# A change to a kernel

A Trainium2 kernel in Tile. Each change is traced through the code before it is run; then its result is given, and at the end why.

## The inputs

From the reference program:

~~~python
D_MODEL = 2048
BATCH = 1
SEQ = 256
DEPTH = 1
Q_BLOCK = 128
ROPE_THETA = 10000.0
NORM_EPS = 1e-6
MLA_HEADS = 8
MLA_NOPE_DIM = 128
MLA_ROPE_DIM = 64
MLA_V_DIM = 128
MLA_Q_LORA = 512
MLA_KV_LORA = 256
MLA_OUT = MLA_HEADS * MLA_V_DIM
DIFF_HEADS = 4
DIFF_HEAD_DIM = 128
DIFF_V_DIM = 2 * DIFF_HEAD_DIM
DIFF_W = DIFF_HEADS * 2 * DIFF_HEAD_DIM
DIFF_OUT = DIFF_HEADS * DIFF_V_DIM
MIX_WIDTH = MLA_OUT + DIFF_OUT
IN_SPLITS = (MLA_Q_LORA, MLA_KV_LORA, MLA_ROPE_DIM, DIFF_W, DIFF_W, DIFF_W)
IN_WIDTH = sum(IN_SPLITS)
MEM_TOKENS = 256
X_HEADS = 4
X_HEAD_DIM = 128
X_WIDTH = X_HEADS * X_HEAD_DIM
FFN_HIDDEN = int(math.ceil(8 * D_MODEL / 3 / 256) * 256)
kernel_name = "hybrid_mla_diffattn_parallel_heads_encoder"
_drawn_inputs = setup_inputs
def setup_inputs(seed: int = 0) -> dict:
    key = jax.random.key(seed)
    ks = iter(jax.random.split(key, 40))
    def dense(shape):
        return jax.random.normal(next(ks), shape, jnp.float32) * (shape[-2] ** -0.5)
    def gain(n):
        return 1.0 + 0.02 * jax.random.normal(next(ks), (DEPTH, n), jnp.float32)
    x = jax.random.normal(next(ks), (BATCH, SEQ, D_MODEL), jnp.float32)
    mem = jax.random.normal(next(ks), (BATCH, MEM_TOKENS, D_MODEL), jnp.float32)
    offsets = jax.random.randint(next(ks), (BATCH, 1), 0, 1024, dtype=jnp.int32)
    positions = jnp.arange(SEQ, dtype=jnp.int32)[None, :] + offsets
    return {
        "x": x,
        "mem": mem,
        "positions": positions,
        "g_mix": gain(D_MODEL),
        "w_in": dense((DEPTH, D_MODEL, IN_WIDTH)),
        "g_q_lat": gain(MLA_Q_LORA),
        "w_uq": dense((DEPTH, MLA_Q_LORA, MLA_HEADS * (MLA_NOPE_DIM + MLA_ROPE_DIM))),
        "g_kv_lat": gain(MLA_KV_LORA),
        "w_ukv": dense((DEPTH, MLA_KV_LORA, MLA_HEADS * (MLA_NOPE_DIM + MLA_V_DIM))),
        "lambda_q1": 0.1 * jax.random.normal(next(ks), (DEPTH, DIFF_HEAD_DIM), jnp.float32),
        "lambda_k1": 0.1 * jax.random.normal(next(ks), (DEPTH, DIFF_HEAD_DIM), jnp.float32),
        "lambda_q2": 0.1 * jax.random.normal(next(ks), (DEPTH, DIFF_HEAD_DIM), jnp.float32),
        "lambda_k2": 0.1 * jax.random.normal(next(ks), (DEPTH, DIFF_HEAD_DIM), jnp.float32),
        "g_diff_sub": gain(DIFF_V_DIM),
        "w_out": dense((DEPTH, MIX_WIDTH, D_MODEL)),
        "g_xattn": gain(D_MODEL),
        "g_mem": gain(D_MODEL),
        "w_xq": dense((DEPTH, D_MODEL, X_WIDTH)),
        "w_xk": dense((DEPTH, D_MODEL, X_WIDTH)),
        "w_xv": dense((DEPTH, D_MODEL, X_WIDTH)),
        "w_xo": dense((DEPTH, X_WIDTH, D_MODEL)),
        "g_ffn": gain(D_MODEL),
        "w_gate": dense((DEPTH, D_MODEL, FFN_HIDDEN)),
        "w_up": dense((DEPTH, D_MODEL, FFN_HIDDEN)),
        "w_down": dense((DEPTH, FFN_HIDDEN, D_MODEL)),
        "g_final": 1.0 + 0.02 * jax.random.normal(next(ks), (D_MODEL,), jnp.float32),
    }
def setup_inputs(seed=0):
    import zlib
    import numpy as np
    out = dict(_drawn_inputs(seed))
    spreads = {}
    factors = {'g_mix': 2.87,
     'g_q_lat': 8.0,
     'g_kv_lat': 8.0,
     'lambda_q1': 2.891,
     'g_diff_sub': 4.916,
     'g_xattn': 8.0,
     'g_mem': 8.0,
     'g_ffn': 4.186,
     'g_final': 2.716}
    for name, (base, spread) in spreads.items():
        noise = np.random.default_rng([zlib.crc32(name.encode()), seed]).standard_normal(out[name].shape)
        drawn = base * np.exp(spread * noise) if base else spread * noise
        out[name] = __import__('jax').numpy.asarray(drawn.astype(out[name].dtype))
    for name, factor in factors.items():
        out[name] = (out[name] * factor).astype(out[name].dtype)
    return out
~~~

## The kernel

This version passes the check below. Parts that the changes do not touch are left out, as marked.

~~~python
import math
from contextlib import ExitStack
import numpy as np
import concourse.bass as bass
import concourse.tile as tile
from concourse import mybir
from concourse.masks import make_identity
from concourse._compat import with_exitstack
F32 = mybir.dt.float32
F32R = mybir.dt.float32r
BF16 = mybir.dt.bfloat16
I32 = mybir.dt.int32
AF = mybir.ActivationFunctionType
ALU = mybir.AluOpType
AX = mybir.AxisListType
P = 128
S = 256
NT = S // P
D = 2048
KT = D // P
NH = 8
DN = 128
DR = 64
QL = 512
KVL = 256
DH = 4
DD = 128
DV = 256
XH = 4
XD = 128
FF = 5632
NFC = FF // 512
NPC = (FF - 512) // 1024
GU_KINDS = "PPWPWPWP"
G_ORDER, U_ORDER = (0, 1, 2, 3, 4, 5, 6, 7), (0, 2, 1, 4, 3, 6, 5, 7)
OUT_KINDS, OUT_ORDERS = ("PPPPWWPP", "PPPPWWWP"), ((0, 1, 2, 3, 4, 6, 5, 7), (0, 1, 2, 4, 3, 5, 7, 6))
DN_KINDS = "PP" + "PPWW" + ("PPWW" + "PPPW") * (NPC // 2)
DN_LAST = DN_KINDS[:-8] + "P" * 8
PLAIN, SUMS = ((0, 0), (0, 1), (1, 0), (1, 1)), ((0, 1), (0, 0), (1, 1), (1, 0))
EPS = 1e-6
LAMBDA_INIT = 0.8 - 0.6 * math.exp(-0.3 * 0)
RMAGIC = 12582912.0
class Split:
    def __init__(self, h, l):
        self.h, self.l = h, l
    def __getitem__(self, idx):
        return Split(self.h[idx], self.l[idx])
def turn_constants(n=5):
    from fractions import Fraction
    pi = Fraction(314159265358979323846264338327950288419716939937510582097494459, 10**62)
    left = 1 / (2 * pi)
    parts = []
    for _ in range(n):
        e = math.floor(math.log2(abs(float(left))))
        q = Fraction(2) ** (e - 11)
        v = round(left / q) * q
        parts.append(float(v))
        left -= v
    return parts
@with_exitstack
def encoder_block(ctx: ExitStack, tc: tile.TileContext, a, out):
    nc = tc.nc
    PS = bass.MemoryType.PSUM
    const = ctx.enter_context(tc.tile_pool(name="const", bufs=1))
    wp = ctx.enter_context(tc.tile_pool(name="wp", bufs=3))
    act = ctx.enter_context(tc.tile_pool(name="act", bufs=24))
    sb = ctx.enter_context(tc.tile_pool(name="sb", bufs=2))
    small = ctx.enter_context(tc.tile_pool(name="small", bufs=4))
    pacc = ctx.enter_context(tc.tile_pool(name="pacc", bufs=4, space=PS))
    pps = ctx.enter_context(tc.tile_pool(name="pps", bufs=4, space=PS))
    attention = ExitStack()
    early = attention.enter_context(tc.tile_pool(name="early", bufs=1))
    tables = ExitStack()
    tp = tables.enter_context(tc.tile_pool(name="tp", bufs=1))
    def mm(o, l, r, start, stop):
        nc.tensor.matmul(o, l.h, r.h, start=start, stop=False)
        nc.tensor.matmul(o, l.h, r.l, start=False, stop=False)
        nc.tensor.matmul(o, l.l, r.h, start=False, stop=stop)
    last_split, last_cast = [None], [None]
    def split_into(dst, src, scale=None, by_vector=False):
        if scale is None:
            last_cast[0] = nc.scalar.copy(out=dst.h, in_=src).ins
            last_split[0] = nc.vector.tensor_tensor(out=dst.l, in0=src, in1=dst.h.bitcast(F32), op=ALU.subtract).ins
        else:
            if by_vector:
                nc.vector.tensor_scalar(out=dst.h, in0=src, scalar1=scale, scalar2=None, op0=ALU.mult)
            else:
                nc.scalar.activation(dst.h, src, AF.Copy, scale=scale)
            nc.vector.scalar_tensor_tensor(
                out=dst.l, in0=src, scalar=scale, in1=dst.h.bitcast(F32), op0=ALU.mult, op1=ALU.subtract
            )
    def act_tile(shape=(P, 4, S), name="act"):
        return Split(
            act.tile(list(shape), F32R, name=name + "_h", tag="act"),
            act.tile(list(shape), F32R, name=name + "_l", tag="act"),
        )
    def weights(src, fine=False, pool=None, before_k=None, cut=None, raw=None):
        nk, ncols = src.shape[1:]
        begun = raw is not None
        if not begun:
            raw = wp.tile([P, 2048], F32, name="wraw", tag="wraw", bufs=3)
        raw = raw[:, :nk * ncols].rearrange("p (k c) -> p k c", k=nk)
# ... lines 103 to 111 left out
        for k in range(0, nk, step):
# ... lines 113 to 115 left out
            else:
                w = [wp.tile([P, 1024], F32R, name=x, tag=x, bufs=4)[:, :n * ncols].rearrange("p (k c) -> p k c", k=n)
# ... lines 118 to 126 left out
        return ks
    def project(actT, pieces, before=None, fine=0):
        accs = [acc_tile() for _ in range(NT)]
        ncols = pieces[0].shape[2]
        nk = sum(src.shape[1] for src in pieces)
        kt = 0
        for i, src in enumerate(pieces):
            if before is not None:
                before(i)
            for w in weights(src, i < fine):
                x = actT(kt)
                for tt in range(NT):
                    mm(accs[tt][:, :ncols], x[tt] if isinstance(x, tuple) else x[:, tt * P:(tt + 1) * P], w,
                       start=kt == 0, stop=kt == nk - 1)
                kt += 1
        return accs
    nat_pool = [early, 7]
    def nat(name):
        pool, bufs = nat_pool
        return pool.tile([P, 512], F32, name=name, tag="nat", bufs=bufs)
    banks = [(pacc, "acc"), (pps, "ps")]
    def acc_tile(name="acc"):
        pool, tag = banks[0]
        return pool.tile([P, 512], F32, name=name, tag=tag)
    def ps_tile(name):
        pool, tag = banks[1]
        return pool.tile([P, 512], F32, name=name, tag=tag)
    def rstd_of(ms, eps, name):
        cols = ms.shape[-1]
        r = small.tile([P, cols], F32, name=name, tag=name, bufs=2)
        nc.vector.tensor_scalar(out=r, in0=ms, scalar1=eps, scalar2=None, op0=ALU.add)
        nc.gpsimd.tensor_tensor(out=r, in0=r, in1=mhalf[:, :cols], op=ALU.pow)
        return r
    def meansq(src, dst, cols, n):
        junk = sb.tile([P, 512], BF16, name="junk", tag="junk", bufs=1)
        nc.scalar.activation(junk[:, :cols], src, AF.Square, scale=n ** -0.5, accum_out=dst)
    sum_pool = []
    def pair_raw(src):
        raw = wp.tile([P, 2048], F32, name="wraw", tag="wraw", bufs=3)
        raw = raw.rearrange("p (b c) -> p b c", b=4)
        tc.keep_in_program_order(nc.sync.dma_start(out=raw, in_=src))
        return raw
    def w_tile(n=2, pool=None):
        pool, tags, bufs = (wp, ("wh", "wl"), 4) if pool is None else (pool, ("wh2", "wl2"), 1)
        return Split(*[pool.tile([P, 1024], F32R, name=x, tag=x, bufs=bufs)[:, :n * 512].rearrange(
            "p (b c) -> p b c", b=n) for x in tags])
    def split_blocks(src, pool=None):
        w = w_tile(src.shape[1], pool)
        split_into(w, src)
        return w
    class Pair:
        def __init__(self, plain=None, forms=None):
            self.plain, self.forms = plain, forms
        def at(self, k, tt):
            return self.plain[:, k, tt * P:(tt + 1) * P] if self.forms is None else self.forms[:, 2 * tt + k, :]
    def summed_pair(a0, a1, in_psum=False):
        f = act_tile((P, 8, P), name="forms")
        s = nat("sums").rearrange("p (n t) -> p n t", n=4)
        a21 = a1[:, 0, :]
        if in_psum:
            a21 = nat("a21")[:, :P]
            nc.scalar.copy(out=a21, in_=a1[:, 0, :])
        nc.vector.tensor_tensor(out=s[:, 0, :], in0=a21, in1=a1[:, 1, :], op=ALU.subtract)
        nc.vector.tensor_tensor(out=s[:, 1, :], in0=a0[:, 0, :], in1=s[:, 0, :], op=ALU.subtract)
        nc.vector.tensor_tensor(out=s[:, 2, :], in0=a0[:, 0, :], in1=a21, op=ALU.subtract)
        nc.vector.tensor_tensor(out=s[:, 3, :], in0=a0[:, 1, :], in1=s[:, 1, :], op=ALU.subtract)
        split_into(f[:, 0:2, :], a0)
        split_into(f[:, 2:4, :], a1)
        split_into(f[:, 4:8, :], s)
        return Pair(forms=f)
    def wide_project(pairs, src, order, kinds, leave, join, closed=(0, 1), before=None):
        accs = [[acc_tile() for _ in range(2)] for _ in range(NT)]
        used = [[False] * 2 for _ in range(NT)]
        summed = [i for i in order if kinds[i] == "W"]
        plain = [i for i in order if i not in summed]
        Q = {}
        for n, i in enumerate(order):
            stop = n == len(order) - 1
            if before is not None:
                before(n)
            raw = pair_raw(src[i])
            if i not in summed:
                w = [split_blocks(raw[:, 2 * k:2 * k + 2, :]) for k in range(2)]
                for tt in range(NT):
                    for oc in range(2):
                        for k in range(2):
                            ends = stop or i == plain[-1] and tt == oc == 1
                            mm(accs[tt][oc], pairs[i].at(k, tt), w[k][:, oc, :], not used[tt][oc],
                               ends and k == 1 and oc in closed)
                            used[tt][oc] = True
                continue
            if i == summed[0]:
                Q = {q: ps_tile(f"q{q}") for q in (1, 5, 7, 6)}
            b11 = split_blocks(raw[:, 1:3, :])
            if sum_pool:
                t = sum_pool[0].tile([P, 4, 512], F32, name="tsum", tag="tsum", bufs=1)
                nc.vector.tensor_tensor(out=t[:, 0:2, :], in0=raw[:, 1:3, :],
                                        in1=raw[:, 0:1, :].to_broadcast([P, 2, 512]), op=ALU.add)
                t13 = split_blocks(t[:, 0:2, :])
                b21 = split_blocks(raw[:, 3:4, :])
                nc.vector.tensor_tensor(out=t[:, 2, :], in0=t[:, 0, :], in1=raw[:, 2, :], op=ALU.add)
                nc.vector.tensor_tensor(out=t[:, 3, :], in0=t[:, 2, :], in1=raw[:, 3, :], op=ALU.add)
                t24 = split_blocks(t[:, 2:4, :], sum_pool[0])
            else:
                b21 = split_blocks(raw[:, 3:4, :])
                t = [soft.tile([P, 512], F32, name="tsum", tag="e", bufs=4) for _ in range(4)]
                t13, t24 = [], []
                for n, (x, y) in enumerate(((raw[:, 1, :], raw[:, 0, :]), (raw[:, 2, :], raw[:, 0, :]),
                                            (t[0], raw[:, 2, :]), (t[2], raw[:, 3, :]))):
                    nc.vector.tensor_tensor(out=t[n], in0=x, in1=y, op=ALU.add)
                    if n < 2:
                        w = Split(*[wp.tile([P, 1024], F32R, name=x, tag=x, bufs=4)[:, :512] for x in ("wh", "wl")])
                    else:
                        w = Split(*[soft.tile([P, 512], F32R, name=x, tag=x, bufs=2) for x in ("pT_h", "pT_l")])
                    split_into(w, t[n])
                    (t13 if n < 2 else t24).append(w)
            own = i == summed[0], i == summed[-1]
            t1, t3, t2, t4 = [t[:, j, :] for t in (t13, t24) for j in range(2)] if sum_pool else t13 + t24
            A11, A12, A21, A22, S5, S6, S7, S3 = [pairs[i].forms[:, n, :] for n in range(8)]
            mm(Q[1], A11, b11[:, 0, :], *own)
            mm(accs[0][1], S3, b11[:, 1, :], False, stop)
            mm(Q[5], S5, t1, *own)
            mm(Q[7], S7, t3, *own)
            mm(accs[0][0], A12, b21[:, 0, :], False, stop)
            mm(Q[6], S6, t2, *own)
            mm(accs[1][0], A22, t4, False, stop)
            if i == summed[-1]:
                leave(Q)
        for tt in range(NT):
            for oc in closed:
                join(tt, oc, accs[tt][oc])
        banks.reverse()
        return accs
    def wide_result(pairs, src, order, kinds):
        res = []
        def leave(Q):
            res[:] = [act.tile([P, 2, 512], F32, name=f"res{tt}", tag="act") for tt in range(NT)]
            q1, x, v, y = res[0][:, 0, :], res[0][:, 1, :], res[1][:, 0, :], res[1][:, 1, :]
            nc.scalar.copy(out=q1, in_=Q[1])
            nc.vector.tensor_tensor(out=v, in0=Q[6], in1=q1, op=ALU.subtract)
            nc.vector.tensor_tensor(out=x, in0=Q[5], in1=v, op=ALU.add)
            nc.vector.tensor_tensor(out=v, in0=v, in1=Q[7], op=ALU.subtract)
            nc.vector.tensor_tensor(out=y, in0=Q[5], in1=v, op=ALU.add)
        def join(tt, oc, acc):
            r = res[tt][:, oc, :]
            nc.vector.tensor_tensor(out=r, in0=acc, in1=r, op=ALU.subtract if (tt, oc) == (1, 0) else ALU.add)
        wide_project(pairs, src, order, kinds, leave, join)
        return res
    def wide_add(pairs, src, order, kinds, oc0, done=None, closed=(0, 1), before=None):
        def x(tt, oc):
            return x_res[tt][:, (oc0 + oc) * 512:(oc0 + oc + 1) * 512]
        def leave(Q):
            v, u = nat("v"), nat("u")
            nc.scalar.copy(out=u, in_=Q[1])
            nc.vector.tensor_tensor(out=v, in0=Q[6], in1=u, op=ALU.subtract)
            nc.vector.tensor_tensor(out=x(0, 0), in0=x(0, 0), in1=Q[1], op=ALU.add)
            nc.vector.tensor_tensor(out=u, in0=Q[5], in1=v, op=ALU.add)
            nc.vector.tensor_tensor(out=v, in0=v, in1=Q[7], op=ALU.subtract)
            nc.vector.tensor_tensor(out=x(1, 1), in0=x(1, 1), in1=Q[5], op=ALU.add)
            nc.vector.tensor_tensor(out=x(0, 1), in0=x(0, 1), in1=u, op=ALU.add)
            nc.vector.tensor_tensor(out=x(1, 0), in0=x(1, 0), in1=v, op=ALU.subtract)
            nc.vector.tensor_tensor(out=x(1, 1), in0=x(1, 1), in1=v, op=ALU.add)
        def join(tt, oc, acc):
            nc.vector.tensor_tensor(out=x(tt, oc), in0=x(tt, oc), in1=acc, op=ALU.add)
            if done is not None:
                done(tt, oc0 + oc)
        return wide_project(pairs, src, order, kinds, leave, join, closed, before)
    LAT = KVL + DR
    lat_raw = wp.tile([P, 2048], F32, name="wraw", tag="wraw", bufs=3)
# ... lines 296 to 299 left out
    first = small.tile([P, 25], F32, name="first", bufs=1)[:, :1]
    nc.scalar.copy(out=first, in_=warm[:, :1])
    warm = warm.bitcast(BF16)
    wps = pps.tile([P, 512], F32, name="wps", tag="ps")
    for n in [512] * 8 + [256] * 3:
        nc.tensor.matmul(wps[:, :n], warm[:, :P], warm[:, :n], start=True, stop=True)
    gains = const.tile([P, 74], F32, name="gains")
    g_mix, g_q, g_kv = gains[:, 0:16], gains[:, 16:20], gains[:, 20:22]
    g_x, g_m, g_f = gains[:, 22:38], gains[:, 38:54], gains[:, 54:70]
    NF = DR // 2 + DD // 2
    posi = early.tile([P, NT], I32, name="posi")
    invf = early.tile([P, NF], F32, name="invf")
    ident = const.tile([P, P], F32, name="ident")
    make_identity(nc, ident)
    mhalf = const.tile([P, 8], F32, name="mhalf")
    nc.gpsimd.memset(mhalf, -0.5)
    class Transposed:
        def __init__(self, src, g, name, first=None):
            self.src, self.g, self.name, self.pieces, self.first = src, g, name, [], first
        def load(self, i, k=0, n=4):
            if k == 0:
                self.pieces.append(act_tile(name=self.name))
            t = self.pieces[i]
            raw = act.tile([P, 4, S], F32, name="xraw", tag="act")
            tc.keep_in_program_order(nc.sync.dma_start(out=raw[:, :n, :], in_=self.src[i, :, k:k + n, :]))
            if i == k == 0 and self.first is not None:
                self.first()
            for j in range(n):
                kt = 4 * i + k + j
                split_into(t[:, k + j, :], raw[:, j, :], self.g[:, kt:kt + 1], self.first is not None and kt == 0)
        def load_one(self, kt):
            self.load(kt // 4, kt % 4, 1)
        def __call__(self, kt):
            return self.pieces[kt // 4][:, kt % 4, :]
    x_res = [const.tile([P, D], F32, name=f"xres{tt}") for tt in range(NT)]
    xss = small.tile([P, NT, 4], F32, name="xss", tag="xss", bufs=1)
# ... lines 336 to 340 left out
    for i in range(8):
# ... lines 342 to 350 left out
        for k, w in enumerate(weights(a["w_in_lat"][i], one_by_one,
                                      before_k=lambda k: one_by_one and x0T.load_one(2 * i + k),
                                      cut=QL if i == 0 else None, raw=lat_raw if i == 0 else None)):
            xk = x0T(2 * i + k)
            for tt in range(NT):
                x = xk[:, tt * P:(tt + 1) * P]
                mm(acc_q[tt], x, w[:, :QL], i + k == 0, i == 7 and k == 1)
                mm(acc_kv[tt][:, :LAT], x, w[:, QL:], i + k == 0, i == 7 and k == 1)
    posf = early.tile([P, NT], F32, name="posf")
    nc.gpsimd.tensor_copy(out=posf, in_=posi)
    ang = tp.tile([P, NT, NF], F32, name="ang")
    for tt in range(NT):
        nc.gpsimd.tensor_scalar(out=ang[:, tt, :], in0=invf, scalar1=posf[:, tt:tt + 1], scalar2=None, op0=ALU.mult)
    a1r = tp.tile([P, NT, NF], F32R, name="a1r")
    nc.gpsimd.tensor_copy(out=a1r, in_=ang)
    a1 = a1r.bitcast(F32)
    a2 = tp.tile([P, NT, NF], F32, name="a2")
    nc.gpsimd.tensor_tensor(out=a2, in0=ang, in1=a1, op=ALU.subtract)
    turns = tp.tile([P, NT, NF], F32, name="turns")
    prod = tp.tile([P, NT, NF], F32, name="prod")
    def less_whole(dst, src):
        nc.gpsimd.tensor_scalar(out=ang, in0=src, scalar1=RMAGIC, scalar2=-RMAGIC, op0=ALU.add, op1=ALU.add)
        nc.gpsimd.tensor_tensor(out=dst, in0=src, in1=ang, op=ALU.subtract)
    cs = turn_constants()
    terms = [(a1, cs[4]), (a2, cs[3]), (a1, cs[3]), (a2, cs[2]), (a1, cs[2]), (a2, cs[1]), (a1, cs[1]), (a2, cs[0]),
             (a1, cs[0])]
    for n, (part, c) in enumerate(terms):
        dst = turns if n == 0 else prod
        nc.gpsimd.tensor_scalar(out=dst, in0=part, scalar1=c, scalar2=None, op0=ALU.mult)
        if n >= 4:
            less_whole(prod, prod)
        if n:
            nc.gpsimd.tensor_tensor(out=turns, in0=turns, in1=prod, op=ALU.add)
    less_whole(turns, turns)
    nc.gpsimd.tensor_scalar(out=prod, in0=turns, scalar1=0.25, scalar2=None, op0=ALU.add)
    less_whole(prod, prod)
    def rope(dst, src, c_t, s_t, heads, half):
        n = heads * 2 * half
        sv = src.rearrange("p (g t f) -> p g t f", g=heads, t=2)
        dv = dst.rearrange("p (g t f) -> p g t f", g=heads, t=2)
        tmp = nat("ropetmp")
        tv = tmp[:, :n].rearrange("p (g t f) -> p g t f", g=heads, t=2)
        for h in range(2):
            nc.vector.tensor_tensor(out=tv[:, :, h, :], in0=sv[:, :, 1 - h, :],
                                    in1=s_t[:, h, :].unsqueeze(1).to_broadcast([P, heads, half]), op=ALU.mult)
            nc.vector.tensor_tensor(out=dv[:, :, h, :], in0=sv[:, :, h, :],
                                    in1=c_t[:, h, :].unsqueeze(1).to_broadcast([P, heads, half]), op=ALU.mult)
        nc.vector.tensor_tensor(out=dst, in0=dst, in1=tmp[:, :n], op=ALU.add)
    def transposed(dst, src, tt, n, gain=None, raw=None):
        pt = ps_tile("pt")
        for j in range(n):
            nc.tensor.transpose(out=pt[:, j * P:(j + 1) * P], in_=src[:, j * P:(j + 1) * P], identity=ident)
        pv = pt[:, :n * P].rearrange("p (j t) -> p j t", t=P)
        if gain is not None:
            g = nat("gT").rearrange("p (j t) -> p j t", t=P) if raw is None else raw[:, :, tt * P:(tt + 1) * P]
            nc.vector.tensor_tensor(out=g[:, :n, :], in0=pv, in1=gain.unsqueeze(2).to_broadcast([P, n, P]),
                                    op=ALU.mult)
            pv = g[:, :n, :]
        split_into(dst[:, :n, tt * P:(tt + 1) * P], pv)
    def rms_rows(c, src, tt, width, n, name):
        nc.vector.tensor_scalar(out=c[:, :width], in0=src[:, :width], scalar1=rstd1[:, tt:tt + 1], scalar2=None,
                                op0=ALU.mult)
        ss = small.tile([P, 1], F32, name="ss", tag="ss")
        meansq(c[:, :n], ss, n, n)
        r = rstd_of(ss, EPS, name)
        nc.vector.tensor_scalar(out=c[:, :n], in0=c[:, :n], scalar1=r, scalar2=None, op0=ALU.mult)
    def diff_project(half, which):
        return project(x0T, [w_in[2 * which + half, i] for i in range(4)])
    cqT = act_tile(name="cqT")
    lat = act_tile(name="lat")
    ckvT, krT = lat[:, 0:2, :], lat[:, 2:4, :]
    for tt in range(NT):
        for c in range(4):
            meansq(x_res[tt][:, c * 512:(c + 1) * 512], xss[:, tt, c:c + 1], 512, D)
    xs1 = small.tile([P, NT], F32, name="xs1", tag="xs1", bufs=1)
    nc.vector.reduce_sum(out=xs1, in_=xss, axis=AX.X)
    rstd1 = rstd_of(xs1, EPS, "rstd1")
    two_pi = float(np.nextafter(np.float32(2 * math.pi), np.float32(0)))
    cosr = early.tile([P, NT, 2, DR // 2], F32, name="cosr")
    sinr = early.tile([P, NT, 2, DR // 2], F32, name="sinr")
    cosd = early.tile([P, NT, 2, DD // 2], F32, name="cosd")
    sind = early.tile([P, NT, 2, DD // 2], F32, name="sind")
    def latents_normalized():
        cqs = [nat("cq") for _ in range(NT)]
        for tt in range(NT):
            rms_rows(cqs[tt], acc_q[tt], tt, QL, QL, "rq")
        with tc.issue_after(last_cast[0]):
            for c_t, s_t, f0, f1 in ((cosr, sinr, 0, DR // 2), (cosd, sind, DR // 2, NF)):
                for h in range(2):
                    nc.scalar.activation(s_t[:, :, h, :], turns[:, :, f0:f1], AF.Sin, scale=two_pi if h else -two_pi)
                    nc.scalar.activation(c_t[:, :, h, :], prod[:, :, f0:f1], AF.Sin, scale=two_pi)
        for t in (cosd, sind):
            for tt in range(NT):
                nc.gpsimd.tensor_scalar(out=t[:, tt], in0=t[:, tt], scalar1=rstd1[:, tt:tt + 1], scalar2=None,
                                        op0=ALU.mult)
        ckvs = [nat("ckv") for _ in range(NT)]
        for tt in range(NT):
            rms_rows(ckvs[tt], acc_kv[tt], tt, KVL + DR, KVL, "rkv")
        for tt in range(NT):
            transposed(cqT, cqs[tt], tt, 4, g_q)
        for tt in range(NT):
# ... lines 452 to 461 left out
    soft = soft_pool.enter_context(tc.tile_pool(name="soft", bufs=2))
    soft.tile([P, 16], F32, name="gap", bufs=1)
    def diff_rope(acc):
        t = act_tile(name="dT")
        for tt in range(NT):
            n = nat("dn")
            rope(n, acc[tt], cosd[:, tt], sind[:, tt], 4, 64)
            transposed(t, n, tt, 4)
        return t
    def values(accs, r=None, n=512):
        t = act_tile((P, NT, 512), name="val")
        for tt in range(NT):
            split_into(t[:, tt, :n], accs[tt][:, :n], None if r is None else r[:, tt:tt + 1])
        return t
    def stationary(wk, xT, nk, name):
        t = act_tile(name=name)
        for hp in range(2):
            ps = ps_tile(name)
            for j in range(2):
                h = hp * 2 + j
                for kt in range(nk):
                    mm(ps[:, j * S:(j + 1) * S], wk[kt][:, h * P:(h + 1) * P], xT[:, kt, :],
                       kt == 0, kt == nk - 1)
            split_into(t[:, 2 * hp:2 * hp + 2, :], ps.rearrange("p (j t) -> p j t", j=2))
        return t
# ... lines 487 to 489 left out
    for tt in range(NT):
# ... lines 491 to 494 left out
    for hg in range(2):
# ... lines 496 to 499 left out
        kT.append(stationary(weights(a["w_ukv_k"][hg]), ckvT, 2, "kT"))
        vv.append(values(project(lambda kt: ckvT[:, kt, :], [a["w_ukv_v"][hg]])))
    mla_split = last_split[0]
    def scores(qs, ks):
        ps = ps_tile("psc")
        for tt in range(NT):
            for n, (q, k) in enumerate(zip(qs, ks)):
                mm(ps[:, tt * S:(tt + 1) * S], q[:, tt * P:(tt + 1) * P], k, n == 0, n == len(qs) - 1)
        return ps.rearrange("p (t k) -> p t k", t=NT)
    def softmax_parts(ps, scale):
        nm = small.tile([P, NT], F32, name="nm", tag="nm", bufs=4)
        nc.vector.tensor_reduce(out=nm, in_=ps, axis=AX.X, op=ALU.max, negate=True)
        nc.vector.tensor_scalar(out=nm, in0=nm, scalar1=scale, scalar2=None, op0=ALU.mult)
        e = soft.tile([P, NT, S], F32, name="e", tag="e", bufs=4)
        ssum = small.tile([P, NT], F32, name="ssum", tag="ssum", bufs=4)
        for tt in range(NT):
            nc.scalar.activation(e[:, tt, :], ps[:, tt, :], AF.Exp, bias=nm[:, tt:tt + 1], scale=scale,
                                 accum_out=ssum[:, tt:tt + 1])
        r = small.tile([P, NT], F32, name="rs", tag="rs", bufs=4)
        nc.vector.reciprocal(out=r, in_=ssum)
        return e, r
    def prob_T(p, t=None):
        pt = ps_tile("ppt")
        for kt in range(NT):
            for tt in range(NT):
                nc.tensor.transpose(out=pt[:, kt * S + tt * P:kt * S + (tt + 1) * P],
                                    in_=p[:, tt, kt * P:(kt + 1) * P], identity=ident)
        if t is None:
            t = Split(soft.tile([P, NT, S], F32R, name="pT_h", tag="pT_h", bufs=2),
                      soft.tile([P, NT, S], F32R, name="pT_l", tag="pT_l", bufs=2))
        split_into(t, pt.rearrange("p (k q) -> p k q", k=NT))
        return t
    def softmax(ps, scale):
        e, r = softmax_parts(ps, scale)
        for tt in range(NT):
            nc.vector.tensor_scalar(out=e[:, tt, :], in0=e[:, tt, :], scalar1=r[:, tt:tt + 1], scalar2=None,
                                    op0=ALU.mult)
        return e
    def heads_out(dst, pTs, v, h):
        po = ps_tile("po")
        for j in range(2):
            for kt in range(NT):
                mm(po[:, j * S:(j + 1) * S], v[:, kt, (h + j) * P:(h + j + 1) * P], pTs[j][:, kt, :],
                   kt == 0, kt == NT - 1)
        split_into(dst, po.rearrange("p (j t) -> p j t", j=2))
    mixT = []
    for hg in range(2):
        t = act_tile(name="mixT")
        mixT.append(t)
        for hp in range(2):
            ps = [scores([qT[hg][:, h, :], qrT[:, 2 * hg + hp, :]], [kT[hg][:, h, :], krT[:, h % 2, :]])
                  for h in (2 * hp, 2 * hp + 1)]
            pTs = [prob_T(softmax(s, (DN + DR) ** -0.5)) for s in ps]
            heads_out(t[:, 2 * hp:2 * hp + 2, :], pTs, vv[hg], 2 * hp)
    lamv = nat("lamv").rearrange("p (n f) -> p n f", n=4)
    tc.keep_in_program_order(nc.sync.dma_start(out=lamv, in_=a["lam"].partition_broadcast(P)))
    nc.gpsimd.tensor_tensor(out=lamv[:, 0::2, :], in0=lamv[:, 0::2, :], in1=lamv[:, 1::2, :], op=ALU.mult)
    ldot = const.tile([P, 2], F32, name="ldot")
    nc.vector.reduce_sum(out=ldot, in_=lamv[:, 0::2, :], axis=AX.X)
    lexp = const.tile([P, 2], F32, name="lexp")
    nc.scalar.activation(lexp, ldot, AF.Exp)
    neg_lam = const.tile([P, 1], F32, name="neg_lam")
    nc.vector.scalar_tensor_tensor(out=neg_lam, in0=lexp[:, 1:2], scalar=-LAMBDA_INIT, in1=lexp[:, 0:1],
                                   op0=ALU.add, op1=ALU.subtract)
    gdb = early.tile([P, DV], F32, name="gdb")
    tc.keep_in_program_order(nc.sync.dma_start(out=gdb, in_=a["g_diff_sub"].partition_broadcast(P)))
    nc.gpsimd.tensor_scalar(out=gdb, in0=gdb, scalar1=1.0 - LAMBDA_INIT, scalar2=None, op0=ALU.mult)
    def diff_probs(dq, dk):
        probs = []
        for hh in range(2):
            (e1, r1), (e2, r2) = [
                softmax_parts(scores([dq[:, 2 * hh + c, :]], [dk[:, 2 * hh + c, :]]), DD ** -0.5) for c in range(2)]
            nr2 = small.tile([P, NT], F32, name="nr2", tag="nr2")
            nc.vector.tensor_scalar(out=nr2, in0=r2, scalar1=neg_lam, scalar2=None, op0=ALU.mult)
            for tt in range(NT):
                nc.vector.tensor_scalar(out=e1[:, tt, :], in0=e1[:, tt, :], scalar1=r1[:, tt:tt + 1], scalar2=None,
                                        op0=ALU.mult)
                nc.vector.scalar_tensor_tensor(out=e1[:, tt, :], in0=e2[:, tt, :], scalar=nr2[:, tt:tt + 1],
                                               in1=e1[:, tt, :], op0=ALU.mult, op1=ALU.add)
            probs.append(e1)
        return probs
    def diff_heads(probs, dv, kinds):
        plain = act_tile(name="diffT") if "P" in kinds else None
        pTs = [prob_T(p) for p in probs]
        pos = [ps_tile("pod") for _ in range(2)]
        for hh in range(2):
            for tt in range(NT):
                for kt in range(NT):
                    mm(pos[hh][:, tt * DV:(tt + 1) * DV], pTs[hh][:, kt, tt * P:(tt + 1) * P],
                       dv[:, kt, hh * DV:(hh + 1) * DV], kt == 0, kt == NT - 1)
        ons = []
        for po in pos:
            ss = small.tile([P, NT], F32, name="ssd", tag="ssd")
            for tt in range(NT):
                meansq(po[:, tt * DV:(tt + 1) * DV], ss[:, tt:tt + 1], DV, DV)
            r = rstd_of(ss, 1e-5, "rd")
            on = nat("on")
            for tt in range(NT):
                nc.vector.scalar_tensor_tensor(out=on[:, tt * DV:(tt + 1) * DV], in0=po[:, tt * DV:(tt + 1) * DV],
                                               scalar=r[:, tt:tt + 1], in1=gdb, op0=ALU.mult, op1=ALU.mult)
            ons.append(on)
        pairs = []
        for hh, on in enumerate(ons):
            pt = ps_tile("pdt")
            for e in range(2):
                for tt in range(NT):
                    nc.tensor.transpose(out=pt[:, e * S + tt * P:e * S + (tt + 1) * P],
                                        in_=on[:, tt * DV + e * P:tt * DV + (e + 1) * P], identity=ident)
            pt = pt.rearrange("p (e t) -> p e t", e=2)
            if kinds[hh] == "W":
                pairs.append(summed_pair(pt[:, :, :P], pt[:, :, P:], True))
            else:
                m = plain[:, 2 * hh:2 * hh + 2, :]
                split_into(m, pt)
                pairs.append(Pair(m))
        return pairs
    def add_out(accs, oc):
        for tt in range(NT):
            xs = x_res[tt][:, oc * 512:(oc + 1) * 512]
            nc.vector.tensor_tensor(out=xs, in0=xs, in1=accs[tt], op=ALU.add)
    with tc.issue_after(mla_split):
        dq0 = diff_rope(acc_dq)
    dk0 = diff_rope(diff_project(0, 1))
    dv0 = values(diff_project(0, 2), rstd1)
    probs = diff_probs(dq0, dk0)
    diff = diff_heads(probs, dv0, OUT_KINDS[1][4:6])
    dq1 = diff_rope(diff_project(1, 0))
    dk1 = diff_rope(diff_project(1, 1))
    probs = diff_probs(dq1, dk1)
    dv1 = values(diff_project(1, 2), rstd1)
    diff += diff_heads(probs, dv1, OUT_KINDS[1][6:])
    def column_T(t, oc, tt, gain, ssq, raw=None):
        xs = x_res[tt][:, oc * 512:(oc + 1) * 512]
        transposed(t, xs, tt, 4, gain[:, 4 * oc:4 * oc + 4], raw)
        meansq(xs, ssq[:, tt, oc:oc + 1], 512, D)
    def rstd_of_sums(ssq, name):
        s1 = small.tile([P, NT], F32, name=name + "s1", tag=name + "s1", bufs=1)
        nc.vector.reduce_sum(out=s1, in_=ssq, axis=AX.X)
        return rstd_of(s1, EPS, name + "r")
    mix = [Pair(t[:, k:k + 2, :]) for t in mixT for k in (0, 2)] + diff
    mT = Transposed(a["memT"], g_m, "mT")
    x1p = []
    x1ss = small.tile([P, NT, 4], F32, name="x1ss", tag="x1ss", bufs=1)
    late = [(0, 6), (0, 7), (1, 1)]
    for h in range(2):
        wide_add(mix, a["w_out"][h], OUT_ORDERS[h], OUT_KINDS[h], 2 * h,
                 before=lambda n: (h, n) in late and mT.load(late.index((h, n))))
    def x1_column(oc):
        x1p.append(act_tile(name="x1T"))
        for tt in range(NT):
            column_T(x1p[oc], oc, tt, g_x, x1ss)
    def x1T(kt):
        return x1p[kt // 4][:, kt % 4, :]
    acc = project(mT, [a["w_xk"][i] for i in range(4)], before=lambda i: x1_column(i - 1) if i else mT.load(3))
    x1_column(3)
    rstdx = rstd_of_sums(x1ss, "x1T")
    mss = small.tile([P, NT, 4], F32, name="mss", tag="mss", bufs=1)
    for tt in range(NT):
        for c in range(2):
            mn = act.tile([P, 1024], F32, name="mn", tag="act")
# ... lines 660 to 662 left out
    ms1 = small.tile([P, NT], F32, name="ms1", tag="ms1", bufs=1)
    nc.vector.reduce_sum(out=ms1, in_=mss, axis=AX.X)
    rstdm = rstd_of(ms1, EPS, "rstdm")
    xkT = act_tile(name="xkT")
    for tt in range(NT):
        n = nat("xk")
        nc.vector.tensor_scalar(out=n, in0=acc[tt], scalar1=rstdm[:, tt:tt + 1], scalar2=None, op0=ALU.mult)
        transposed(xkT, n, tt, 4)
    acc = project(x1T, [a["w_xq"][i] for i in range(4)])
    xqT = act_tile(name="xqT")
    for tt in range(NT):
        n = nat("xq")
        nc.vector.tensor_scalar(out=n, in0=acc[tt], scalar1=rstdx[:, tt:tt + 1], scalar2=None, op0=ALU.mult)
        transposed(xqT, n, tt, 4)
    pxT = [act_tile(name="pxT") for _ in range(2)]
    ps = [scores([xqT[:, h, :]], [xkT[:, h, :]]) for h in range(XH)]
    for h in range(XH):
        prob_T(softmax(ps[h], XD ** -0.5), pxT[h // 2][:, h % 2 * 2:h % 2 * 2 + 2, :])
    xv = values(project(mT, [a["w_xv"][i] for i in range(4)]), rstdm)
    xoT = act_tile(name="xoT")
    for half in range(2):
        heads_out(xoT[:, 2 * half:2 * half + 2, :], [pxT[half][:, 0:2, :], pxT[half][:, 2:4, :]], xv, 2 * half)
    x2raw, x2p = [], []
    x2ss = small.tile([P, NT, 4], F32, name="x2ss", tag="x2ss", bufs=1)
    for oc in range(4):
        accs = project(lambda kt: xoT[:, kt, :], [a["w_xo"][oc, 0]])
        x2p.append(act_tile(name="x2T"))
        x2raw.append(act.tile([P, 4, S], F32, name="x2T_f", tag="act"))
        for tt in range(NT):
            xs = x_res[tt][:, oc * 512:(oc + 1) * 512]
            nc.vector.tensor_tensor(out=xs, in0=xs, in1=accs[tt], op=ALU.add)
            column_T(x2p[oc], oc, tt, g_f, x2ss, x2raw[oc])
    rstdf = rstd_of_sums(x2ss, "x2T")
    def x2T(kt):
        return x2p[kt // 4][:, kt % 4, :]
    soft_pool.close()
    attention.close()
    wsum = ctx.enter_context(tc.tile_pool(name="wsum", bufs=1))
    sum_pool.append(wsum)
    nat_pool[:] = wsum, 5
    def normalized_pairs():
        rb = nat("rb")
        rps = ps_tile("rps")
        for tt in range(NT):
            nc.vector.tensor_copy(out=rb[:, tt * P:(tt + 1) * P], in_=rstdf[:, tt:tt + 1].to_broadcast([P, P]))
            nc.tensor.transpose(out=rps[:, tt * P:(tt + 1) * P], in_=rb[:, tt * P:(tt + 1) * P], identity=ident)
        rrow = nat("rrow")
        nc.scalar.copy(out=rrow[:, :S], in_=rps[:, :S])
        for xr in x2raw:
            nc.vector.tensor_tensor(out=xr, in0=xr, in1=rrow[:, :S].unsqueeze(1).to_broadcast([P, 4, S]), op=ALU.mult)
        pairs = []
        t, n = None, 4
        for i, kind in enumerate(GU_KINDS):
            xr = x2raw[i // 2][:, i % 2 * 2:i % 2 * 2 + 2, :]
            if kind == "P":
                if n == 4 and "P" in GU_KINDS[i + 1:]:
                    t, n = act_tile(name="x2n"), 0
                elif n == 4:
                    t = Split(*[wsum.tile([P, 2, S], F32R, name="odd" + x, tag="odd" + x, bufs=1) for x in "hl"])
                    n = 0
                split_into(t[:, n:n + 2, :], xr)
                pairs.append(Pair(t[:, n:n + 2, :]))
                n += 2
            else:
                pairs.append(summed_pair(xr[:, :, :P], xr[:, :, P:]))
        return pairs
    def narrow_chunk(c):
        ga = project(x2T, [a["w_gate0"][0, i] for i in range(4)])
        xn = normalized_pairs()
        ua = project(x2T, [a["w_up0"][0, i] for i in range(4)])
        t = act_tile(name="hT")
        for tt in range(NT):
            r = rstdf[:, tt:tt + 1]
            sg = nat("sg")
            nc.scalar.activation(sg, ga[tt], AF.Silu, scale=r)
            h = nat("h")
            nc.vector.scalar_tensor_tensor(out=h, in0=ua[tt], scalar=r, in1=sg, op0=ALU.mult, op1=ALU.mult)
            transposed(t, h, tt, 4)
        return [Pair(t[:, 0:2, :]), Pair(t[:, 2:4, :])], xn
    def wide_chunk(c, kinds):
        g = wide_result(xn, a["w_gate"][c], G_ORDER, GU_KINDS)
        for tt in range(NT):
# ... lines 745 to 749 left out
        if kinds[2] == "P":
            spare = Split(*[wsum.tile([P, 2, S], F32R, name="hT2" + x, tag="hT2" + x, bufs=1) for x in "hl"])
        pts = []
        for oc in range(2):
# ... lines 754 to 769 left out
    fss = small.tile([P, NT, 7], F32, name="fss", tag="fss", bufs=1)
# ... lines 771 to 773 left out
    for gi, (chunks, order) in enumerate(groups):
# ... lines 775 to 779 left out
        src = [a["w_dn"][h, pair0:pair0 + len(hp)] for h in range(2)]
# ... lines 781 to 786 left out
        gfb = [act.tile([P, 1024], F32, name="gfb", tag="act") for _ in range(2)]
        for c in range(2):
            nc.gpsimd.dma_start(out=gfb[c], in_=a["g_final"][:, c * 1024:(c + 1) * 1024].partition_broadcast(P))
        def final_square(tt, oc):
            meansq(x_res[tt][:, oc * 512:(oc + 1) * 512], fss[:, tt, oc:oc + 1], 512, D)
        def final_gain(tt, oc):
            xs = x_res[tt][:, oc * 512:(oc + 1) * 512]
            nc.vector.tensor_tensor(out=xs, in0=xs, in1=gfb[oc // 2][:, oc % 2 * 512:(oc % 2 + 1) * 512], op=ALU.mult)
        def xT(kt):
            return tuple(hp[kt // 2].at(kt % 2, tt) for tt in range(NT))
        wide_add(hp, src[0], order, kinds, 0, final_square)
        accs = wide_add(hp, src[1], (0, 1, 2, 3, 4), DN_LAST[-8:], 2, closed=(1,))
        summed_up = last_split[0]
        kts = [2 * i + k for i in (5, 6, 7) for k in range(2)]
        kt = 0
# ... lines 802 to 810 left out
        add_out([accs[tt][0] for tt in range(NT)], 2)
        for tt in range(NT):
# ... lines 813 to 816 left out
        oc = 3
        for tt in range(NT):
# ... lines 819 to 827 left out
            rf = small.tile([P, 1], F32, name="rf", tag="rf")
# ... lines 829 to 835 left out
            nc.vector.scalar_tensor_tensor(out=xr[:, 1536:], in0=xr[:, 1536:], scalar=rf, in1=gfb[1][:, 512:],
                                           op0=ALU.mult, op1=ALU.mult)
            nc.vector.tensor_scalar(out=xr[:, 1280:1536], in0=xr[:, 1280:1536], scalar1=rf, scalar2=None,
                                    op0=ALU.mult)
            nc.sync.dma_start(out=orow[:, 1280:], in_=xr[:, 1280:])
def _pieces(w, ncols=512, nk=4):
    k, n = w.shape
    return w.reshape(k // (nk * P), nk, P, n // ncols, ncols).transpose(3, 0, 2, 1, 4)
def _pairs(w, order):
    k, n = w.shape
    b = w.reshape(k // 256, 2, P, n // 1024, 2, 512).transpose(3, 0, 2, 1, 4, 5)
    return np.stack([np.stack([b[:, i, :, r, c] for r, c in (SUMS if kind == "W" else PLAIN)], axis=2)
                     for i, kind in enumerate(order)], axis=1)
def _by_partition(v):
    return v.reshape(-1, P).T
def _lay_out(i):
# ... lines 852 to 861 left out
    arrays = {
# ... lines 863 to 867 left out
        "invf": invf[None],
        "gains": gains,
        "lam": lam[None],
        "g_diff_sub": i["g_diff_sub"],
        "g_final": i["g_final"][None],
        "w_in": _pieces(w_in[:, QL + KVL + DR:]),
        "w_in_lat": _pieces(w_in[:, :QL + KVL + DR], QL + KVL + DR, 2)[0],
        "w_uq_r": _pieces(uq[:, :, DN:].reshape(QL, -1))[0, 0],
        "w_uq_n": _pieces(uq[:, :, :DN].reshape(QL, -1))[:, 0],
        "w_ukv_k": _pieces(ukv[:, :, :DN].reshape(KVL, -1), nk=2)[:, 0],
        "w_ukv_v": _pieces(ukv[:, :, DN:].reshape(KVL, -1), nk=2)[:, 0],
        "w_out": np.concatenate([_pairs(i["w_out"][0][:, 1024 * h:1024 * h + 1024], OUT_KINDS[h]) for h in range(2)]),
        "w_xq": _pieces(i["w_xq"][0])[0],
        "w_xk": _pieces(i["w_xk"][0])[0],
        "w_xv": _pieces(i["w_xv"][0])[0],
        "w_xo": _pieces(i["w_xo"][0]),
        "w_gate0": _pieces(i["w_gate"][0][:, :512]),
        "w_up0": _pieces(i["w_up"][0][:, :512]),
        "w_gate": _pairs(i["w_gate"][0][:, 512:], GU_KINDS),
        "w_up": _pairs(i["w_up"][0][:, 512:], GU_KINDS),
        "w_dn": np.concatenate([_pairs(i["w_down"][0][:, :1024], DN_KINDS), _pairs(i["w_down"][0][:, 1024:], DN_LAST)]),
        "w_down": _pieces(i["w_down"][0][-768:, 1024:], nk=2),
    }
    return {k: np.ascontiguousarray(v) for k, v in arrays.items()}
def kernel(**inputs):
    import concourse.bacc as _bacc
    from concourse.bass_utils import run_bass_kernel_spmd as _run
    nc = _bacc.Bacc("TRN2", target_bir_lowering=False, num_devices=1)
    arrays = _lay_out({k: np.asarray(v) for k, v in inputs.items()})
    aps = {
        n: nc.dram_tensor(f"in_{n}", v.shape, mybir.dt.from_np(v.dtype), kind="ExternalInput").ap()
        for n, v in arrays.items()
    }
    out = nc.dram_tensor("out_0", (S, D), F32, kind="ExternalOutput").ap()
    with tile.TileContext(nc, schedule_with_timeline_sim=True) as tc:
        encoder_block(tc, aps, out)
    r = _run(nc, [{f"in_{n}": v for n, v in arrays.items()}], core_ids=[0])
    return r.results[0]["out_0"].reshape(1, S, D)
~~~

## The check

Each version is built for the chip and then run in the instruction-level simulator with its race detector on. The run must end, and the outputs must be finite and agree with the reference within bounds. A version can fail by a data race, a semaphore race, a deadlock, NaN or inf, wrong values, a read of memory that it has not written, or a refusal by the build. The simulator fills memory that was never written with NaN and refuses most reads of bytes that still belong to an earlier tile. Tile gives a tile its slot at its first write; tiles of one tag take their slots in the order in which the code first writes them, while other ready work may be reordered; a deadlock over slots is found when the kernel is built. The race detector takes semaphore waits and drains, with what follows from them, as order. Queue order serves between TensorE's matmuls and transposes, except in the row-tile case below; on another engine it does not order a compute instruction's write after an earlier compute instruction's read, whatever the distance. It also counts as data races, when nothing orders them, two engines on one PSUM bank and 32-partition quadrant, reads included; two matmuls from different row tiles of one tiling mode into one bank and quadrant; and two Pool instructions in which different Q7 cores both read or both write the same 16 partitions, the cores being counted from each operand's start partition. A wait on an engine's compute instruction covers its earlier compute instructions. Most reads of SBUF or PSUM bytes last written under another tensor's name are refused, padding included.

## Change 1, to the kernel above

~~~diff
--- before.py
+++ after.py
@@ -34,6 +34,7 @@
 GU_KINDS = "PPWPWPWP"
 G_ORDER, U_ORDER = (0, 1, 2, 3, 4, 5, 6, 7), (0, 2, 1, 4, 3, 6, 5, 7)
 OUT_KINDS, OUT_ORDERS = ("PPPPWWPP", "PPPPWWWP"), ((0, 1, 2, 3, 4, 6, 5, 7), (0, 1, 2, 4, 3, 5, 7, 6))
+XO_KINDS = "WP"
 DN_KINDS = "PP" + "PPWW" + ("PPWW" + "PPPW") * (NPC // 2)
 DN_LAST = DN_KINDS[:-8] + "P" * 8
 PLAIN, SUMS = ((0, 0), (0, 1), (1, 0), (1, 1)), ((0, 1), (0, 0), (1, 1), (1, 0))
@@ -244,12 +245,14 @@
             t1, t3, t2, t4 = [t[:, j, :] for t in (t13, t24) for j in range(2)] if sum_pool else t13 + t24
             A11, A12, A21, A22, S5, S6, S7, S3 = [pairs[i].forms[:, n, :] for n in range(8)]
             mm(Q[1], A11, b11[:, 0, :], *own)
-            mm(accs[0][1], S3, b11[:, 1, :], False, stop)
+            mm(accs[0][1], S3, b11[:, 1, :], not used[0][1], stop)
             mm(Q[5], S5, t1, *own)
             mm(Q[7], S7, t3, *own)
-            mm(accs[0][0], A12, b21[:, 0, :], False, stop)
+            mm(accs[0][0], A12, b21[:, 0, :], not used[0][0], stop)
             mm(Q[6], S6, t2, *own)
-            mm(accs[1][0], A22, t4, False, stop)
+            mm(accs[1][0], A22, t4, not used[1][0], stop)
+            for tt, oc in ((0, 1), (0, 0), (1, 0)):
+                used[tt][oc] = True
             if i == summed[-1]:
                 leave(Q)
         for tt in range(NT):
@@ -396,15 +399,19 @@
             nc.vector.tensor_tensor(out=dv[:, :, h, :], in0=sv[:, :, h, :],
                                     in1=c_t[:, h, :].unsqueeze(1).to_broadcast([P, heads, half]), op=ALU.mult)
         nc.vector.tensor_tensor(out=dst, in0=dst, in1=tmp[:, :n], op=ALU.add)
-    def transposed(dst, src, tt, n, gain=None, raw=None):
+    def transposed(dst, src, tt, n, gain=None, raw=None, by_scalar=False):
         pt = ps_tile("pt")
         for j in range(n):
             nc.tensor.transpose(out=pt[:, j * P:(j + 1) * P], in_=src[:, j * P:(j + 1) * P], identity=ident)
         pv = pt[:, :n * P].rearrange("p (j t) -> p j t", t=P)
         if gain is not None:
             g = nat("gT").rearrange("p (j t) -> p j t", t=P) if raw is None else raw[:, :, tt * P:(tt + 1) * P]
-            nc.vector.tensor_tensor(out=g[:, :n, :], in0=pv, in1=gain.unsqueeze(2).to_broadcast([P, n, P]),
-                                    op=ALU.mult)
+            if by_scalar:
+                for j in range(n):
+                    nc.scalar.activation(g[:, j, :], pv[:, j, :], AF.Copy, scale=gain[:, j:j + 1])
+            else:
+                nc.vector.tensor_tensor(out=g[:, :n, :], in0=pv, in1=gain.unsqueeze(2).to_broadcast([P, n, P]),
+                                        op=ALU.mult)
             pv = g[:, :n, :]
         split_into(dst[:, :n, tt * P:(tt + 1) * P], pv)
     def rms_rows(c, src, tt, width, n, name):
@@ -541,7 +548,11 @@
             for kt in range(NT):
                 mm(po[:, j * S:(j + 1) * S], v[:, kt, (h + j) * P:(h + j + 1) * P], pTs[j][:, kt, :],
                    kt == 0, kt == NT - 1)
-        split_into(dst, po.rearrange("p (j t) -> p j t", j=2))
+        po = po.rearrange("p (j t) -> p j t", j=2)
+        if dst is None:
+            return summed_pair(po[:, :, :P], po[:, :, P:], True)
+        split_into(dst, po)
+        return Pair(dst)
     mixT = []
     for hg in range(2):
         t = act_tile(name="mixT")
@@ -630,7 +641,7 @@
     diff += diff_heads(probs, dv1, OUT_KINDS[1][6:])
     def column_T(t, oc, tt, gain, ssq, raw=None):
         xs = x_res[tt][:, oc * 512:(oc + 1) * 512]
-        transposed(t, xs, tt, 4, gain[:, 4 * oc:4 * oc + 4], raw)
+        transposed(t, xs, tt, 4, gain[:, 4 * oc:4 * oc + 4], raw, raw is not None)
         meansq(xs, ssq[:, tt, oc:oc + 1], 512, D)
     def rstd_of_sums(ssq, name):
         s1 = small.tile([P, NT], F32, name=name + "s1", tag=name + "s1", bufs=1)
@@ -679,18 +690,18 @@
     for h in range(XH):
         prob_T(softmax(ps[h], XD ** -0.5), pxT[h // 2][:, h % 2 * 2:h % 2 * 2 + 2, :])
     xv = values(project(mT, [a["w_xv"][i] for i in range(4)]), rstdm)
-    xoT = act_tile(name="xoT")
-    for half in range(2):
-        heads_out(xoT[:, 2 * half:2 * half + 2, :], [pxT[half][:, 0:2, :], pxT[half][:, 2:4, :]], xv, 2 * half)
+    xoT = act_tile(name="xoT")[:, 0:2, :]
+    xo = [heads_out([None, xoT][half], [pxT[half][:, 0:2, :], pxT[half][:, 2:4, :]], xv, 2 * half)
+          for half in range(2)]
     x2raw, x2p = [], []
     x2ss = small.tile([P, NT, 4], F32, name="x2ss", tag="x2ss", bufs=1)
+    wide_add(xo, a["w_xo2"], (0, 1), XO_KINDS, 0)
     for oc in range(4):
-        accs = project(lambda kt: xoT[:, kt, :], [a["w_xo"][oc, 0]])
+        if oc >= 2:
+            add_out(project(lambda kt: tuple(xo[kt // 2].at(kt % 2, tt) for tt in range(NT)), [a["w_xo"][oc - 2, 0]]), oc)
         x2p.append(act_tile(name="x2T"))
         x2raw.append(act.tile([P, 4, S], F32, name="x2T_f", tag="act"))
         for tt in range(NT):
-            xs = x_res[tt][:, oc * 512:(oc + 1) * 512]
-            nc.vector.tensor_tensor(out=xs, in0=xs, in1=accs[tt], op=ALU.add)
             column_T(x2p[oc], oc, tt, g_f, x2ss, x2raw[oc])
     rstdf = rstd_of_sums(x2ss, "x2T")
     def x2T(kt):
@@ -880,7 +891,8 @@
         "w_xq": _pieces(i["w_xq"][0])[0],
         "w_xk": _pieces(i["w_xk"][0])[0],
         "w_xv": _pieces(i["w_xv"][0])[0],
-        "w_xo": _pieces(i["w_xo"][0]),
+        "w_xo2": _pairs(i["w_xo"][0][:, :1024], XO_KINDS)[0],
+        "w_xo": _pieces(i["w_xo"][0][:, 1024:]),
         "w_gate0": _pieces(i["w_gate"][0][:, :512]),
         "w_up0": _pieces(i["w_up"][0][:, :512]),
         "w_gate": _pairs(i["w_gate"][0][:, 512:], GU_KINDS),
~~~

### Trace

1. The diff, hunk by hunk.
- Constant `XO_KINDS = "WP"`.
- `wide_project`: the three `accs` matmuls of a "W" pair take `start = not used[tt][oc]`, and `used` is then set for (0,1), (0,0), (1,0). Banks: the four acc tiles.
- `transposed`: new argument `by_scalar`, which runs four ScalarE copies scaled by `gain[:, j:j + 1]` from the `pt` bank into `raw`.
- `heads_out`: `dst is None` returns `summed_pair(..., True)`, otherwise `Pair(dst)`. Tags act and nat.
- `column_T`: passes `raw is not None`.
- Cross-attention output: `xo` is one summed pair and one plain pair. Columns 0-1023 go through `wide_add`, columns 1024-2047 through `project` and `add_out`.
- `_lay_out`: `w_xo2` is added, and `w_xo` is cut to columns 1024 on.

2. Start flags with W first. Order is (0, 1), so `summed = [0]` and `plain = [1]`. Trip n=0, i=0: `stop` is False and every `used` is False. Q gets `own = (True, True)`: each of the four Q banks opens and closes in one `mm`. `accs[0][1]`, `accs[0][0]` and `accs[1][0]` start with True and stop with False. `accs[1][1]` is not touched. Trip n=1, i=1: `stop` is True. (0,0), (0,1) and (1,0) have `used` True and so add. (1,1) at k=0 has `not used` True and starts, and at k=1 adds. `ends and k == 1 and oc in closed` stops all four. Each acc is a [P, 512] F32 tile, a whole 2 KiB bank, so no start clears another group's bits; the Trainium skill's PSUM page makes the bank by quadrant the cleared zone. Had the old `False` stayed, the first writes would have met stale bits; `not used[...]` closes that.

3. Does the new flag alter older callers? Where a plain pair precedes a summed one, `used[tt][oc] = True` has been set for all four, so the flag is False as before. Both `OUT_ORDERS` begin at pairs of kind P, and `G_ORDER` and `U_ORDER` begin with pair 0, kind P. The `order` of the down groups is left out, but the flag now follows actual use in any order.

4. Does the inner loop `for n, (x, y) in enumerate(...)` spoil the outer `n`? `sum_pool` is empty here, since `sum_pool.append(wsum)` comes later, so this branch runs and leaves n=3. `stop` was computed before it, and the outer `for` assigns n=1 next. `before` is None. No effect.

5. Slots in that branch. wh/wl, 4 slots: b11, b21 and two t13 tiles make 4, all read by the seven matmuls that follow. Pair 1's two blocks wait for slots of these four tiles, whose readers do not depend on pair 1. Tag e: four [P, 512] tiles in 4 slots, the same 2 KiB as [P, 2, 256]; the earlier softmax tiles end with their `prob_T`. pT_h/pT_l: two tiles in 2 slots. `soft_pool.close()` comes after the oc loop, so the pool is open.

6. PSUM slots. `banks` was reversed twice by the two w_out calls, so acc comes from pacc and ps from pps. The wide call takes 4 acc and 4 ps tiles. Before it, pps holds po of the two halves, released by their splits; Q follows. `leave(Q)` needs only Q and `x_res`, so Q is freed without waiting on pair 1. No cycle.

7. This call adds a third `banks.reverse()`. From here acc tiles come from pps and ps tiles from pacc. Both pools have 4 one-bank buffers, and `acc_tile` and `ps_tile` read `banks` at each call. Column 0: `pt` takes a pacc slot, freed by the join of `accs[0][0]`, which needs only finished matmuls. Column 2: two acc tiles from pps, where Q is already consumed. Parts of `wide_chunk` and the tail are left out; in the printed lines the only direct `pps.tile` is `wps`, long before. Each later stage holds the same number of tiles per pool with the names swapped, so no printed line meets a shortage.

8. `heads_out(None, ...)`: `po` is viewed as [P, 2, 256]. a0 is tokens 0-127 and a1 tokens 128-255, each [P, 2, 128]. Operands: `a21` is copied to SBUF by ScalarE; then a21 − a1[1], a0[0] − s0, a0[0] − a21 and a0[1] − s1 each read one PSUM tensor. `split_into` reads one PSUM and one SBUF tensor. The rule of at most one PSUM input on VectorE holds. All operands start at partition 0. ScalarE and VectorE share the po bank; Tile serializes same-bank accesses of two engines within a tensor.

9. Forms: index 2·tt + k gives A11, A12, A21, A22 = forms 0..3, then S5, S6, S7, S3 from s. The unpacking `A11, A12, A21, A22, S5, S6, S7, S3` matches. `f` is fully written by the 0:2, 2:4 and 4:8 splits before the matmuls. `Pair.at` on forms returns tokens of tt for k, so `project` with a tuple gets x[tt] of width 128, as `mm` expects. kt 0,1 are heads 0,1 from xo[0]; kt 2,3 are heads 2,3 from xo[1].

10. `xoT = act_tile(name="xoT")[:, 0:2, :]` goes through `Split.__getitem__`. `Pair(dst)` indexes k in 0..1: in range and written by half 1's split. The older call with `mixT` ignores the return value.

11. Weights. `_pairs` on 512 × 1024: reshape (2, 2, 128, 1, 2, 512), transpose to (1, 2, 128, 2, 2, 512); each kind stacks four blocks to (1, 128, 4, 512), then (1, 2, 128, 4, 512), and `[0]` gives (2, 128, 4, 512). `src[i]` is (128, 4, 512), as `pair_raw` wants. Pair 0 is SUMS: B12, B11, B22, B21, so `raw[:, 1:3]` is B11, B22. Pair 1 is PLAIN. `_pieces` on columns 1024 on gives (2, 1, 128, 4, 512); indices `[oc - 2, 0]` are 0 and 1. The input tensors are built from all of `arrays`, so `w_xo2` exists.

12. Is the product right? Take q1 = A11·B11, S6 = A11 − A21 + A22, t2 = B11+B12+B22, v = Q6 − q1, u = Q5 + v. C11 = q1 + A12·B21 comes from x(0,0) += Q1 and the acc. For C12 the acc has S3·B22, S3 = A12 − A11 + A21 − A22, and u adds (A21 − A22)(B11+B12) + S6·t2 − A11·B11. The B11 terms: A21 − A22 + A11 − A21 + A22 − A11 = 0. B12: A21 − A22 + S6 = A11. B22: S6 + S3 = A12. Correct. C21: acc A22·t4, minus v − Q7 with S7 = A11 − A21, t3 = B22 + B12: B11 gives A22 − (A22 − A21) = A21, B12 and B22 give A22 − S6 + S7 = 0, B21 gives A22. Correct. C22: Q5 + v − Q7 gives A22 on B22 and A21 on B12, and B11 gives A21 − A22 − A21 + A22 = 0. Correct.

13. Each column of `x_res` receives the output once: 0 and 1 through leave and join, 2 and 3 through `add_out`. The removed add in the tt loop is thus replaced, before `column_T` reads the column.

14. `by_scalar`: `gain[:, j:j + 1]` is [P, 1] F32 in SBUF, legal as an ACTIVATE scale. Four j slices fill g[:, 0:4, :], and the following `split_into` reads exactly those. ScalarE rereading its own output needs a wait, which Tile emits from the tracked access. The result equals the former multiply.

15. Act slots: at the output stage mT 8, pxT 4, xv 2, forms 2, xoT 2 make 18 of 24; later x2T 8, x2raw 4, xo 4 make 16. In `narrow_chunk`: 12 + 4 (x2n) + 6 (forms) + 2 (hT) = 24, with xo free after column 3's matmuls. nat: sums, a21, v, u within 7.

16. Nothing found fails. Rounding grows only by the few additions of step 12 on split operands. The riskiest new access is the first write of the three accumulators by the summed pair, closed by `not used[...]`; the remaining doubt is the bank swap in lines left out. Forecast: the version passes.

Verdict before the run: it passes the check (chance of passing: 88 in 100).

### Result

The version passed the check. It also gave the right result on a Trainium2 chip.

## Why change 1 passed

A near version read memory that it had not written, or went out of bounds:

~~~text
RuntimeError: Attempt to read data for psum tensor acc_4112 (id: 133) accessed memory that's potentially conflicting with
  - acc_3659 (line 151, id: 116)
~~~

From that version to this one:

~~~diff
--- before.py
+++ after.py
@@ -35,5 +35,5 @@
 G_ORDER, U_ORDER = (0, 1, 2, 3, 4, 5, 6, 7), (0, 2, 1, 4, 3, 6, 5, 7)
 OUT_KINDS, OUT_ORDERS = ("PPPPWWPP", "PPPPWWWP"), ((0, 1, 2, 3, 4, 6, 5, 7), (0, 1, 2, 4, 3, 5, 7, 6))
-XO_KINDS = "PW"
+XO_KINDS = "WP"
 DN_KINDS = "PP" + "PPWW" + ("PPWW" + "PPPW") * (NPC // 2)
 DN_LAST = DN_KINDS[:-8] + "P" * 8
@@ -246,10 +246,12 @@
             A11, A12, A21, A22, S5, S6, S7, S3 = [pairs[i].forms[:, n, :] for n in range(8)]
             mm(Q[1], A11, b11[:, 0, :], *own)
-            mm(accs[0][1], S3, b11[:, 1, :], False, stop)
+            mm(accs[0][1], S3, b11[:, 1, :], not used[0][1], stop)
             mm(Q[5], S5, t1, *own)
             mm(Q[7], S7, t3, *own)
-            mm(accs[0][0], A12, b21[:, 0, :], False, stop)
+            mm(accs[0][0], A12, b21[:, 0, :], not used[0][0], stop)
             mm(Q[6], S6, t2, *own)
-            mm(accs[1][0], A22, t4, False, stop)
+            mm(accs[1][0], A22, t4, not used[1][0], stop)
+            for tt, oc in ((0, 1), (0, 0), (1, 0)):
+                used[tt][oc] = True
             if i == summed[-1]:
                 leave(Q)
@@ -690,9 +692,9 @@
     xv = values(project(mT, [a["w_xv"][i] for i in range(4)]), rstdm)
     xoT = act_tile(name="xoT")[:, 0:2, :]
-    xo = [heads_out([xoT, None][half], [pxT[half][:, 0:2, :], pxT[half][:, 2:4, :]], xv, 2 * half)
+    xo = [heads_out([None, xoT][half], [pxT[half][:, 0:2, :], pxT[half][:, 2:4, :]], xv, 2 * half)
           for half in range(2)]
     x2raw, x2p = [], []
     x2ss = small.tile([P, NT, 4], F32, name="x2ss", tag="x2ss", bufs=1)
-    wide_add(xo, a["w_xo2"], (1, 0), XO_KINDS, 0)
+    wide_add(xo, a["w_xo2"], (0, 1), XO_KINDS, 0)
     for oc in range(4):
         if oc >= 2:
~~~

The summed pair is the first writer of its accumulators. `XO_KINDS = "WP"` with order `(0, 1)` puts the W pair at n=0, when every `used[tt][oc]` is False. `not used[0][1]`, `not used[0][0]` and `not used[1][0]` therefore open those three banks. The loop `used[tt][oc] = True` then makes the plain pair add to them, while `accs[1][1]`, untouched so far, is opened by the plain pair.

The near version also put its summed pair first: `"PW"` with `(1, 0)`. There the three matmuls passed a literal `False`. A first matmul that accumulates reads its bank, which still held an earlier tile: the message names `acc_4112` over `acc_3659`. The first such access is likely `accs[0][1]`; the message does not name the matmul. The refusal rule is the checker's, from the message. The Trainium skill's PSUM page states the chip's rule: without `first_mm`, a matmul adds wherever the bit is set.

A second fault stood behind it (not run). With `used` left False, the plain pair would have started the three banks again, which on the chip drops the summed pair's terms. The passing version has neither.

The trace in hindsight. The forecast was right. Step 2 decided it: it traced both trips and said that with the old `False` "the first writes would have met stale bits", which the near run bears out. It did not spell out that without the `used` update the plain pair would on the chip overwrite the sums. Step 12's algebra, step 11's shapes and step 15's counts of 18, 16 and 24 recount correctly. Step 7, on the third `banks.reverse()`, and the down groups in step 3 rested partly on left-out lines; the pass settles those doubts for this build and input.

To carry over. When a reordering lets a different branch write an accumulator first, check that this branch takes its start flag from actual use and records that use, so that its first matmul starts the bank and the next branch adds.
